# A change to a kernel

A Trainium2 kernel in raw Bass. Each change is traced through the code before it is run; then its result is given, and at the end why.

## The inputs

From the reference program:

~~~python
D_MODEL = 1024
BATCH = 1
SEQ = 512
DEPTH = 1
D_MIX = D_MODEL
DN_WIDTH = D_MIX // 2
DN_HEAD_K = 128
DN_HEAD_V = 128
DN_HEADS = DN_WIDTH // DN_HEAD_V
CONV_WIDTH = 4
CHUNK = 64
DF_WIDTH = D_MIX - DN_WIDTH
DF_HEAD_QK = 64
DF_HEAD_V = 2 * DF_HEAD_QK
DF_HEADS = DF_WIDTH // DF_HEAD_V
Q_BLOCK = 128
EPS = 1e-6
DN_QK = DN_HEADS * DN_HEAD_K
DN_V = DN_HEADS * DN_HEAD_V
DF_QK = DF_HEADS * 2 * DF_HEAD_QK
DF_V = DF_HEADS * DF_HEAD_V
COL_SIZES = (DN_QK, DN_QK, DN_V, DN_V, DN_HEADS, DN_HEADS, DF_QK, DF_QK, DF_V, DF_V)
IN_COLS = sum(COL_SIZES)
COL_OFFSETS = tuple(int(o) for o in np.cumsum(COL_SIZES)[:-1])
N_META = 16
D_FF = 2816
RET_HEADS = 4
RET_DK = 256
RET_DV = 512
RET_CHUNK = 128
ATT_HEADS = 8
ATT_DH = 128
IDX_HEADS = 8
IDX_DH = 64
TOPK_MAX = 256
DSA_QBLOCK = 32
ROPE_THETA = 10000.0
RET_QK = RET_HEADS * RET_DK
RET_V = RET_HEADS * RET_DV
ATT_W = ATT_HEADS * ATT_DH
IDX_Q = IDX_HEADS * IDX_DH
D_IN = sum(IN_SPLITS)
_drawn_inputs = setup_inputs
def setup_inputs(seed=0):
    out = dict(first_inputs(seed))
    for name, value in second_inputs(seed + 1).items():
        if name != "x":
            out[name + "_2"] = value
    return out
def setup_inputs(seed=0):
    import zlib
    import numpy as np
    out = dict(_drawn_inputs(seed))
    spreads = {}
    factors = {'q_gain': 2.765,
     'k_gain': 3.041,
     'lambda_q1': 8.0,
     'lambda_k1': 8.0,
     'lambda_k2': 21.64,
     'df_out_gain': 2.93,
     'ffn1_norm_2': 5.893,
     'mix_norm_2': 4.23,
     'ffn2_norm_2': 7.811,
     'final_norm_2': 8.269,
     'lambda_q2': 3.98}
    for name, (base, spread) in spreads.items():
        noise = np.random.default_rng([zlib.crc32(name.encode()), seed]).standard_normal(out[name].shape)
        drawn = base * np.exp(spread * noise) if base else spread * noise
        out[name] = __import__('jax').numpy.asarray(drawn.astype(out[name].dtype))
    for name, factor in factors.items():
        out[name] = (out[name] * factor).astype(out[name].dtype)
    return out
~~~

## The kernel

This version passes the check below. Parts that the changes do not touch are left out, as marked.

~~~python
from contextlib import ExitStack
import numpy as np
import concourse.bass as bass
from concourse import mybir
F32 = mybir.dt.float32
F32R = mybir.dt.float32r
ALU = mybir.AluOpType
ACT = mybir.ActivationFunctionType
AX = mybir.AxisListType
P = 128
D = 1024
KD = D // P
T = 512
M = 16
TT = M + T
HALF = TT // 2
TQ = slice(M, TT)
NQ = T // P
# ... lines 19 to 25 left out
DF_STEPS = DF_H * NQ
CH = 64
# ... lines 28 to 39 left out
RING = 4
LO_PIECES = 4
# ... lines 42 to 60 left out
        for key in aside_results(point):
# ... lines 62 to 110 left out
        for key, blocks in done_beside(s):
            add(key, blocks)
    for key, blocks in done_beside(IX_STEPS):
# ... lines 114 to 119 left out
        for key, blocks in filled(2 * s):
# ... lines 121 to 123 left out
        for key, blocks in filled(2 * s + 1):
# ... lines 125 to 167 left out
def norms_after(j):
    return (2 * (j - 9), 2 * (j - 9) + 1) if j >= 9 else ()
POINTS = 18
ASIDE_DENSE = [("dqk", 0), ("dqk", 4)] + [("dz", j) for j in range(4)] + [("dv", 1)] + \
    [("dqk", j + c) for j in range(1, 4) for c in (0, 4)] + [("z", j) for j in range(4)]
DF_START = 2 * POINTS
SHARE = [2, 2, 1] + [1, 2] * 5 + [1, 2, 2, 2, 2]
FIRST_POINT = -2
STRETCHES = [(8, -2, -2), (6, -1, -1), (82, 0, 38), (16, 39, 46), (16, 47, 54), (32, 55, 70)]
LAST_POINT = DF_START + 2 * (DF_STEPS - 1) + 8
def aside_units():
    return [(key, u) for key in ASIDE_DENSE for u in range(32 if key[0] == "dv" else 8)]
def dense_points():
    units, points = aside_units(), []
    for count, first, last in STRETCHES:
# ... lines 183 to 188 left out
    assert len(points) == len(units)
# ... lines 190 to 194 left out
def aside_blocks(p):
    ends = [at for at, (key, u) in zip(DENSE_POINTS, ASIDE_UNITS) if u % 8 == 7]
    return sum(at < p for at in ends)
# ... lines 198 to 205 stand in the diff
    p = dense_done(("dqk", i)) + 1
    return p + 1 if (p + 1) % POINTS == POINTS - 1 else p
def norm_at(p, stage):
    return [i for i in range(8) if norm_point(i) + stage == p]
def df_at(p, late):
    s, odd = divmod(p - DF_START, 2)
    s -= late
    return s if 0 <= s < DF_STEPS else None
def aside_results(p):
    keys = [k for key in ASIDE_DENSE if dense_done(key) == p for k in ([("dv", 0), key] if key[0] == "dv" else [key])]
# ... lines 216 to 224 left out
SQUARES_VECTOR = 4
WARMING = 4
ATT_STEPS = ATT_H * NQ
PAIR_STEPS = 2 * NQ
# ... lines 229 to 237 left out
def att_head(s):
    pair, j, _ = att_step(s)
# ... lines 240 to 246 left out
    for key, _ in projection_keys(g):
# ... lines 248 to 257 left out
def done_beside(s):
    units, keys = beside(s), dict(projection_keys(0))
    last = {u[0]: u for u in projection_units(0)}
    return [(u[0], keys[u[0]]) for u in units if u == last[u[0]]]
def fill_places():
    units, complete = {}, {}
    for g in range(ATT_H // 2):
        todo = projection_units(g + 1)
        cost, places, before = sum(u[3] for u in todo), 2 * PAIR_STEPS, 0
        for u in todo:
            at = 2 * PAIR_STEPS * g + before * places // cost
# ... lines 269 to 279 left out
PLACE = {}
FREE = {}
_bank, _count, _main, _delta, _first = {}, {}, 1, 0, 0
for _key, _ in RESULTS:
# ... lines 284 to 287 left out
    elif _key in ASIDE_DENSE:
        _p = {("dv", 1): (2, 2), ("dqk", 4): (0, 1), ("dz", 1): (0, 1), ("dz", 3): (0, 1), ("dqk", 5): (2, 1)}.get(_key, (4, 1))
    elif _key in [("ho", i) for i in LATE_HEADS]:
# ... lines 291 to 293 left out
    elif _key[0] in ("qkv", "ab", "ab_t"):
# ... lines 295 to 301 left out
    elif _key in (("rq", 0, 0), ("rq", 0, 1)):
        _p = (_key[2], 1)
    elif _key[0] in ("aq", "ak", "av", "AS", "AP", "AV"):
# ... lines 305 to 318 left out
    elif _key[0] in ("PT", "PV"):
# ... lines 320 to 328 left out
BLOCK = {}
# ... lines 330 to 332 left out
    BLOCK[_key] = _b
# ... lines 334 to 336 left out
    elif _key[0] in ("dv", "rv"):
        READY[_key] = ("used", _b + 4)
    elif _key[0] in ("hn", "ho"):
# ... lines 340 to 344 left out
BLOCKS = _b
BLOCKS_PADDED = -(-BLOCKS // RING) * RING
CONST = {}
def constants():
# ... lines 349 to 364 left out
    out, at = [], 0
    for name, m in parts.items():
        CONST[name] = (at, at + m.shape[1])
# ... lines 368 to 370 left out
N_CONST = constants().shape[1]
CAUSAL = CONST["causal"][0]
N_KEPT = CONST["causal"][1]
# ... lines 374 to 399 left out
class Own:
    def __init__(self, engine, sem):
        self.engine, self.sem, self.count, self.last = engine, sem, 0, None
    def own(self, ins):
        self.count += 1
        ins.then_inc(self.sem, 1)
        self.last = (self.sem, self.count)
    def sig(self, ins, sem, value):
        ins.then_inc(sem, 1)
        self.last = (sem, value)
    def sync(self):
        self.engine.wait_ge(*self.last)
def build(nc, w_dram, x_dram, meta_dram, const_dram, small_dram, rot_dram, dec_dram, out_dram):
    with ExitStack() as ctx:
        def sb(name, shape, dt=F32, scope=ctx):
            return scope.enter_context(nc.sbuf_tensor(name, shape, dt))
        def sem(name):
            return ctx.enter_context(nc.semaphore(name))
        w_raw = [sb(f"w_raw{i}", [P, 1024]) for i in range(RING)]
# ... lines 419 to 427 stand in the diff
        psum = [ctx.enter_context(nc.psum_tensor(f"slot{i}", [P, 1024], F32)) for i in range(SLOTS)]
        with ExitStack() as scope:
            x_hi = sb("x_hi", [P, KD, TT], F32R, scope)
            x_lo = sb("x_lo", [P, KD, TT], F32R, scope)
        with ExitStack() as scope:
            att_hi = sb("att_hi", [P, ATT_H, T], F32R, scope)
            att_lo = sb("att_lo", [P, ATT_H, T], F32R, scope)
        with ExitStack() as scope:
            relu = [sb(f"relu{i}", [P, 2, T], F32, scope) for i in range(2)]
        with ExitStack() as scope:
            yr = sb("yr", [P, KD, T], F32, scope)
            y_hi = sb("y_hi", [P, 4, T], F32R, scope)
            y_lo = sb("y_lo", [P, 4, T], F32R, scope)
        sb("x_area", [P, 2, KD * TT])
        with ExitStack() as scope:
            fb = lambda name, shape, dt=F32, scope=scope: sb(name, shape, dt, scope)
# ... lines 444 to 449 stand in the diff
                mixed_lo = fb("mixed_lo", [P, KD, T], F32R, after)
            state0 = fb("state", [P, 4, P])
            work = [fb(f"dn_{name}", [P, 4, P]) for name in DN_WORK[:-2]]
            work += [x[:, 0:T].rearrange("p (h c) -> p h c", h=4) for x in xt]
            Sx = [[fb(f"score{i}{c}", [P, T]) for c in range(2)] for i in range(2)]
            Pm = [Sx[i][0] for i in range(2)]
            PTs = fb("prob_t", [P, T])
            sz = qkv[:, 4:12, 0:2 * P].rearrange("p (a j) t -> p a j t", a=2)
            mx = [fb(f"mx{i}", [P, 2]) for i in range(2)]
            sums_ = [fb(f"sum{i}", [P, 2]) for i in range(2)]
            ab = fb("ab", [P, NQ, 8])
            tA = fb("tA", [P, NQ, 4])
            tB = fb("tB", [P, NQ, 4])
            beta = fb("beta", [P, NQ, 4])
            g = fb("g", [P, NQ, 4])
            g_chunk = fb("g_chunk", [P, 2, NQ, 4])
            nea = fb("nea", [P, 4])
            sm = fb("sm", [P, 4, NQ, 4])
# ... lines 468 to 473 stand in the diff
            f_lo = sb("f_lo", [P, KF, TT], F32R, scope)
        with ExitStack() as mix:
            mb = lambda name, shape, dt=F32, scope=mix: sb(name, shape, dt, scope)
            x2_hi = mb("x2_hi", [P, KD, TT], F32R)
            x2_lo = mb("x2_lo", [P, KD, TT], F32R)
            with ExitStack() as scope:
# ... lines 480 to 522 left out
        s_small = sem("small_loaded")
        s_const = sem("const_loaded")
# ... lines 525 to 527 left out
        s_hi = sem("w_hi_made")
        s_half = sem("first_half_block_loaded")
        s_halfhi = sem("first_half_block_hi_made")
        s_warm = sem("warming_tile_set")
        s_lo = sem("w_lo_made")
        s_used = sem("w_block_used")
        s_res = sem("result_ready")
        s_evac = {p: sem(f"evac_bank{p[0]}_{p[1]}") for p in sorted({(a, b) for a, b, _ in PLACE.values()})}
# ... lines 536 to 541 stand in the diff
        s_rsd = sem("rs_used")
        s_xt = sem("xt_made")
        s_uhi = sem("unscaled_x_hi_made")
        s_ulo = sem("unscaled_x_lo_made")
# ... lines 546 to 584 left out
        rv_lo, rvm = y_lo, const[:, CAUSAL:N_KEPT]
        rst_lo = y_hi[:].rearrange("p a c -> p (a c)")
        def ret_scores(buffer, kt):
# ... lines 588 to 593 stand in the diff
            return halves(slot(key)[:])[:, :, 0:HALF]
        def evac_in(key, g):
            s_, v = evac_at(key)
            return s_, v + g
# ... lines 598 to 603 stand in the diff
        def wait_result(eng, key):
            kind, value = READY[key]
            eng.wait_ge({"used": s_used, "summed": s_sqd, "result": s_res}[kind], value)
        def evac_at(key):
            bank, n, count = PLACE[key]
            return s_evac[bank, n], count
        def wait_evac(eng, key):
            eng.wait_ge(*evac_at(key))
        def slot(key):
            bank, n, _ = PLACE[key]
# ... lines 614 to 617 left out
        def heads(ap):
            return ap.rearrange("p (h c) -> p h c", h=4)
# ... lines 620 to 623 left out
        def _(sp):
# ... lines 625 to 631 left out
            sp.dma_start(const[:, CAUSAL:N_KEPT], const_dram[:, CAUSAL:N_KEPT]).then_inc(s_small, 16)
            sp.dma_start(const1[:], const_dram[:, N_KEPT:N_CONST]).then_inc(s_small, 16)
            sp.dma_start(h[:, :, 0:M], meta_dram).then_inc(s_small, 16)
            with sp.Fori(1, BLOCKS_PADDED // RING) as i:
                for j in range(RING):
                    sp.wait_ge(s_lo, i * (RING * LO_PIECES) + LO_PIECES * (j + 1 - RING))
# ... lines 638 to 642 left out
        def _(act):
            A = Own(act, s_a)
            made = {"w": 0, "sq": 0, "rs": 0, "x": 0, "table": None}
            def w_split(upto):
                while made["w"] < min(upto + 1, BLOCKS_PADDED):
# ... lines 648 to 651 left out
                    nc.scalar.activation(w_hi[b % RING][:], w_raw[b % RING][:], ACT.Copy).then_inc(s_hi, 1)
                    made["w"] += 1
            def ahead(key, blocks=1):
# ... lines 655 to 670 stand in the diff
                if made["table"] != LN_EXP:
                    nc.scalar.preload_act_table_set(LN_EXP)
                    made["table"] = LN_EXP
# ... lines 674 to 676 left out
                if w == T:
                    src, dst = slot(key)[:, 0:T], rs0 if key == ("norm", 0) else rs[r % 2][:, 0:T]
                else:
                    src = slot(key)[:].rearrange("p (a c) -> p a c", a=2)[:, :, 0:HALF]
                    dst = rs[r % 2][:].rearrange("p (a c) -> p a c", a=2)
# ... lines 682 to 692 left out
            def copy_out(key, dst, func=ACT.Copy, w=T):
                wait_result(act, key)
                src = slot(key)[:, 0:w] if w != TT else ps_all(key)
                A.sig(nc.scalar.activation(halves(dst) if w == TT else dst, src, func), *evac_at(key))
            def ffn(i, c0):
# ... lines 698 to 701 left out
                act.wait_ge(s_sqd, made["sq"] - KD)
                def w_next(b, g, per):
# ... lines 704 to 706 left out
                    nc.scalar.activation(w_hi[b % RING][:], w_raw[b % RING][:], ACT.Copy).then_inc(s_hi, 1)
                made["table"] = None
                def pair(g, first):
                    for j in range(2):
# ... lines 711 to 714 left out
                        nc.scalar.activation(square[j][:, 0:width], square[j][:, 0:width], ACT.Silu).then_inc(s_fsilu, 1)
                        w_next(b0 + 2 * (first + j) + 1, g, 4)
                        act.wait_ge(s_xt, g * 2 + (m0 + first + j + 1))
                        nc.scalar.activation(f_hi[:, g * 2 + (first + j), c0:TT], xt[j][:, c0:TT], ACT.Copy).then_inc(s_xhi, 1)
# ... lines 719 to 725 left out
                if i == 1:
                    for j in range(KD + 1):
                        if j < KD:
                            w_split(b1 + 3 * j + RING - 1)
                        if j:
                            wait_evac(act, ("down", i, j - 1))
                            nc.scalar.activation(x_hi[:, j - 1, :], h[:, j - 1, :], ACT.Copy, scale=sml("mix_gain", j - 1)).then_inc(s_uhi, 1)
                        if j < KD:
                            w_split(b1 + 3 * j + 2 + RING - 1)
                else:
                    for j in range(KD - 1):
                        w_split(b1 + 3 * j + 3 + RING - 1)
                        act.wait_ge(s_acc, SQUARES_BEFORE_LAST + 2 * j + 1)
                        nc.scalar.activation(h[:, j, TQ], h[:, j, TQ], ACT.Copy, scale=sml("final_gain", j)).then_inc(s_gained, 1)
# ... lines 740 to 748 left out
            act.dma_start(const[:, 0:CAUSAL], const_dram[:, 0:CAUSAL]).then_inc(s_const, 16)
# ... lines 750 to 752 left out
            for k in range(KD):
                if k % 2 == 0:
                    act.wait_ge(s_x[k // 2], 16)
                nc.scalar.activation(mixed_hi[:, k, :], h[:, k, TQ], ACT.Copy, scale=sml("norm_gain", k)).then_inc(s_uhi, 1)
                if k == 0:
                    act.wait_ge(s_half, 16)
                    nc.scalar.activation(w_hi[0][:, 0:512], w_raw[0][:, 0:512], ACT.Copy).then_inc(s_halfhi, 1)
                elif k == 1:
                    act.wait_ge(s_raw[0], 16)
                    nc.scalar.activation(w_hi[0][:, 512:1024], w_raw[0][:, 512:1024], ACT.Copy).then_inc(s_hi, 1)
                    made["w"] = 1
                elif k == KD - 1:
                    w_split(2)
# ... lines 766 to 771 stand in the diff
            srcs = [qkv[:, j, :] for j in range(8)]
            for j in range(8):
                key = ("qkv", j)
                ahead(key)
                wait_evac(act, key)
                A.sig(nc.scalar.activation(qkv[:, j, :], qkv[:, j, :], ACT.Silu), s_silu, j + 1)
                if j >= 3:
                    x_high(1, j - 3, M)
            ahead(("qkv", 8))
            x_high(1, 5, M)
            A.sync()
            squares(srcs[0:2])
            for j in range(9, 13):
                ahead(("qkv", j) if j < 12 else ("ab",))
                for i in norms_after(j):
                    rsqrt(("hn", i), 1.0, T)
                    squares(srcs[i + 2:i + 3])
# ... lines 789 to 794 stand in the diff
            A.sync()
            A.own(nc.scalar.activation(tA[:], tA[:], ACT.Ln, bias=1.0))
            A.sig(nc.scalar.activation(nea[:], sml("a_log", 0, 4), ACT.Exp), s_da, 1)
            made["table"] = None
            for j in range(8, 12):
                A.own(nc.scalar.activation(qkv[:, j, :], qkv[:, j, :], ACT.Silu))
            w_split(BLOCK[ASIDE_DENSE[0]] + RING - 1)
# ... lines 802 to 809 left out
            def aside():
# ... lines 811 to 814 left out
                for key in ASIDE_DENSE:
                    if dense_done(key) == p:
                        name, j = key
                        if name == "dv":
                            for i in range(2):
                                wait_result(act, ("dv", i))
# ... lines 821 to 824 left out
                        src, dst = slot(key)[:, 0:T], (dsz if name == "dz" else dqk)[:, j % 8, :]
                        if name == "z":
                            src, dst = src.rearrange("p (a t) -> p a t", a=2), sz[:, :, j, :]
# ... lines 828 to 881 left out
            for n in range(NQ):
# ... lines 883 to 894 left out
                A.sig(nc.scalar.activation(u[:].rearrange("p h c -> p (h c)"), slot(("u", n))[:, 0:T], ACT.Copy), *evac_at(("u", n)))
                for _ in range(4):
                    aside()
                wait_result(act, ("o", n))
                A.sig(nc.scalar.activation(qkv[:, 0:4, n * P:n * P + P], heads(slot(("o", n))[:, 0:T]), ACT.Copy), *evac_at(("o", n)))
                aside()
# ... lines 901 to 909 stand in the diff
            rsqrt(("ho", 7), 1.0 / P, T)
            made["table"] = None
            for j in range(4):
# ... lines 913 to 928 left out
            def rotate(key, half, w, heads=None):
# ... lines 930 to 933 left out
                else:
                    act.wait_ge(s_sqd, made["sq"] - KD)
# ... lines 936 to 946 left out
            for j in range(4):
# ... lines 948 to 950 left out
                if j == 0:
                    act.wait_ge(s_turned, TURNED[("ik",)])
                    nc.scalar.activation(ik[0:64, :], ik[64:128, :], ACT.Copy).then_inc(s_ik, 1)
            def pack(at):
                for c, part in ((0, x2_hi), (16, x2_hi), (32, x2_lo)):
                    nc.scalar.activation(xm[:, :, c:c + 16], part[:, :, at:at + 16], ACT.Copy).then_inc(s_xm, 1)
# ... lines 957 to 1024 left out
            act.wait_ge(s_used, BLOCK[("av", ATT_H // 2 - 1, 1)] + 2)
# ... lines 1026 to 1035 left out
            for hd in range(RET_H):
# ... lines 1037 to 1039 left out
                for j in range(1 if hd else 2, 4):
# ... lines 1041 to 1044 left out
                    dst = square[j % 2][:, 0:T] if j < 2 else square[j % 2][:]
# ... lines 1046 to 1109 left out
        def _(dve):
            V = Own(dve, s_v)
            made = {"rs": 0, "x": 0, "acc": 0}
            def split(makers, c0=0, k0=0, hi=x_hi, lo=x_lo, ks=None):
                d0 = c0 if hi is x_hi else 0
                ks = ks or range(k0, k0 + len(makers))
                def low(m, k):
                    dve.wait_ge(s_xhi, m + 1)
                    V.sig(nc.vector.tensor_tensor(lo[:, k, d0:], xt[m % 2][:, c0:TT],
                                                  hi[:, k, d0:].bitcast(F32), ALU.subtract), s_xlo, m + 1)
# ... lines 1120 to 1140 left out
                V.sig(nc.vector.tensor_tensor(dst[0:8, 0:T], slot(key)[0:8, 0:T], scale[0:8], ALU.mult), s_few, {"ab": 1, "iw": 2}[name])
# ... lines 1142 to 1147 left out
            for k in range(KD):
# ... lines 1149 to 1151 left out
                nc.vector.scalar_tensor_tensor(mixed_lo[:, k, :], h[:, k, TQ], sml("norm_gain", k), mixed_hi[:, k, :].bitcast(F32),
                                               ALU.mult, ALU.subtract).then_inc(s_ulo, 1)
                if 0 <= k - 3 < SQUARES_VECTOR:
                    V.own(nc.vector.tensor_tensor(squares0[k - 3], h[:, k - 3, TQ], h[:, k - 3, TQ], ALU.mult))
            for k in range(1, KD):
                if k >= SQUARES_VECTOR:
                    dve.wait_ge(s_sq, k + 1 - SQUARES_VECTOR)
# ... lines 1159 to 1218 left out
            dve.wait_ge(s_small, 48)
# ... lines 1220 to 1317 left out
            for n in range(NQ):
# ... lines 1319 to 1381 left out
                for c in range(2):
# ... lines 1383 to 1388 left out
                    last = i == 2 * NQ - 1
# ... lines 1390 to 1404 left out
            def head_out(i):
                def maker(dst, m):
                    src = qkv[:, i, :] if i < 4 else dqk[:, i - 4, :] if i in HO_POINT else dst
# ... lines 1408 to 1416 left out
                    if i < 4:
                        src, dst = (x.rearrange("p (a t) -> p a t", a=2) for x in (src, dst))
# ... lines 1419 to 1449 left out
            def ffn(i, c0):
# ... lines 1451 to 1453 left out
                norm = rs[r % 2][:, 0:TT - c0]
                b0, m0 = BLOCK[("gate", i, 0)], made["x"]
                wide, f0 = c0 == 0, (i - 1) * KF
                def pair(g, first):
                    for j in range(2):
# ... lines 1459 to 1473 left out
                        nc.vector.tensor_tensor(f_lo[:, g * 2 + f, c0:TT], xt[j][:, c0:TT],
                                                f_hi[:, g * 2 + f, c0:TT].bitcast(F32), ALU.subtract).then_inc(s_xlo, 1)
# ... lines 1476 to 1486 left out
                def down(key, j, c, hw):
# ... lines 1488 to 1490 left out
                    src = slot(key)[:, 0:hw]
                    if hw == TT:
                        hh, src = halves(hh), ps_all(key)
# ... lines 1494 to 1506 left out
                for j in range(KD - 1 if i == 2 else KD):
                    down(("down", i, j), j, 0, w)
                    if i == 1:
                        dve.wait_ge(s_uhi, KD + j + 1)
                        nc.vector.scalar_tensor_tensor(x_lo[:, j, :], h[:, j, :], sml("mix_gain", j), x_hi[:, j, :].bitcast(F32),
                                                       ALU.mult, ALU.subtract).then_inc(s_ulo, 1)
# ... lines 1513 to 1517 left out
                def out_part(a, i):
                    k0, k1 = OUT_PARTS[i]
                    part = h[:, k0:k1, M + a * 256:M + a * 256 + 256]
                    norm = rs[0][:, a * 256:a * 256 + 256]
# ... lines 1522 to 1543 left out
            def rotated(key, table, dst, w, rows=slice(0, P)):
# ... lines 1545 to 1547 left out
                src = slot(key)[:, 0:T] if w == T else ps_all(key)
# ... lines 1549 to 1678 left out
            for hd in range(RET_H):
# ... lines 1680 to 1738 left out
                def ret_out(d):
                    def maker(dst, m):
# ... lines 1741 to 1743 left out
                        src = ret_y[:, d, :]
# ... lines 1745 to 1774 left out
        def _(pe):
            done = {"sq": 0, "acc": 0}
            def begin(key):
                for last in FREE[key]:
                    wait_evac(pe, last)
                return slot(key)
            def mm(out, lhsT, rhs, start, stop):
                return nc.tensor.matmul(out, lhsT, rhs, start=start, stop=stop)
            def mm3(out, a, b, start, stop):
# ... lines 1784 to 1801 stand in the diff
                done["acc"] += 2 * n
                pe.wait_ge(s_acc, done["acc"])
                if w == T:
                    m = mm(ps[:, 0:T], K("ones"), square[1][:, 0:T], True, True)
                else:
                    for a in range(2):
                        m = mm(ps[:, a * 512:a * 512 + HALF], K("ones"), square[1][:, a * HALF:a * HALF + HALF], True, True)
                m.then_inc(s_res, 1)
            def dense(key, parts, x=(x_hi, x_lo), made_before=None, order=range(KD), made=s_xlo):
                ps = begin(key)
                b = BLOCK[key]
                if b:
                    pe.wait_ge(s_lo, LO_PIECES * (b + 1))
                w = (w_hi[b % RING], w_lo[b % RING])
                for i, k in enumerate(order):
                    if made_before is not None:
                        pe.wait_ge(made, made_before + i + 1)
                    if b == 0:
                        pe.wait_ge(s_lo, k * LO_PIECES // KD + 1)
# ... lines 1821 to 1825 left out
            ALL = [(0, 0, HALF), (512, HALF, TT)]
            pe.wait_ge(s_warm, 1)
            for _ in range(WARMING):
                mm(slot(("norm", 0))[:, 0:T], square[0][:, 0:P], square[0][:, 0:T], True, True)
            unscaled = (mixed_hi, mixed_lo)
# ... lines 1831 to 1842 stand in the diff
                for n in range(NQ):
                    m = nc.tensor.transpose(ps[:, n * 8:n * 8 + 8], src[0:8, n * P:n * P + P], const[0:8, 0:8])
# ... lines 1845 to 1854 stand in the diff
            def four(key, f):
                ps = begin(key)
                for hd in range(4):
                    m = f(ps[:, hd * P:hd * P + P], hd)
                m.then_inc(s_res, 1)
            point = [FIRST_POINT]
            def aside():
                p = point[0]
                point[0] += 1
                for key, u in [unit for at, unit in zip(DENSE_POINTS, ASIDE_UNITS) if at == p]:
                    if u == 0:
                        begin(key)
# ... lines 1867 to 1869 left out
                    if u % 8 == 0:
                        pe.wait_ge(s_lo, LO_PIECES * (b + 1))
                    w = (w_hi[b % RING], w_lo[b % RING])
                    if key[0] == "dv":
                        k, n = divmod(u, 4)
                        tk, ww = slice(M + n * P, M + n * P + P), slice(k % 2 * 512, k % 2 * 512 + 512)
                        m = mm3(slot(("dv", n // 2))[:, n % 2 * 512:n % 2 * 512 + 512], (x_hi[:, k, tk], x_lo[:, k, tk]),
                                (w[0][:, ww], w[1][:, ww]), k == 0, k == KD - 1)
                    else:
                        k = u
                        m = mm3(slot(key)[:, 0:T], (w[0][:, k * P:k * P + P], w[1][:, k * P:k * P + P]),
                                (x_hi[:, k, TQ], x_lo[:, k, TQ]), k == 0, k == KD - 1)
# ... lines 1882 to 1891 stand in the diff
                if s is not None:
                    j, n = s // NQ, s % NQ
                    ps = begin(("S", j, n))
                    for c in range(2):
                        r = slice(64 * c, 64 * c + 64)
                        m = mm(ps[:, c * 512:c * 512 + (n + 1) * P], dqk[r, j, n * P:n * P + P], dqk[r, 4 + j, 0:(n + 1) * P], True, True)
                    m.then_inc(s_res, 1)
                e = df_at(p, 2)
                if e is not None:
# ... lines 1901 to 1905 left out
                    m.then_inc(s_res, 1)
                e = df_at(p, 3)
                if e is not None:
                    j, n, i = e // NQ, e % NQ, e % 2
                    wait_evac(pe, ("PT", j, n))
                    ps = begin(("PV", j, n))
                    for kt in range(n + 1):
                        m = mm(ps[:, 0:P], dv[:, kt, j * P:j * P + P], PTs[:, kt * P:kt * P + P], kt == 0, kt == n)
                    m.then_inc(s_res, 1)
            aside()
            pe.wait_ge(s_dn, 1)
            ps = begin(("sm",))
            for i, name in enumerate(("tri", "suffix")):
                mm(ps[:, 4 * NQ * i:4 * NQ * (i + 1)], K(name), g[:].rearrange("p n h -> p (n h)"), True, True)
            m = mm(ps[:, 8 * NQ:16 * NQ], K("ones"), g_chunk[:].rearrange("p c n h -> p (c n h)"), True, True)
            m.then_inc(s_res, 1)
            aside()
            for n in range(NQ):
                tok = slice(n * P, n * P + P)
                pe.wait_ge(s_dn, dnv("gB", n))
                four(("gcb", n), lambda o, hd: nc.tensor.transpose(o, gB[:, hd, :], K("ident")))
                four(("N0", n), lambda o, hd: mm(o, qkv[:, 4 + hd, tok], qkv[:, 4 + hd, tok], True, True))
                four(("A0", n), lambda o, hd: mm(o, qkv[:, 4 + hd, tok], qkv[:, hd, tok], True, True))
# ... lines 1929 to 1931 left out
                four(("U0", n), lambda o, hd: nc.tensor.transpose(o, Tm[:, hd, :], K("ident")))
# ... lines 1933 to 1955 left out
                for c in range(2):
# ... lines 1957 to 1964 left out
                    if c:
                        pe.wait_ge(s_dn, dnv("qg", n))
                        ps = begin(("o", n))
                        for hd in range(4):
                            mm(ps[:, hd * P:hd * P + P], vnew[:, hd, :], AT[:, hd, :], hd == 0, False)
                            for e in range(1 if n == 0 else 0, 2):
                                at = hd * P + e * CH
                                m = mm(ps[:, at:at + CH], state[e][:, hd, :], qg[:, hd, e * CH:e * CH + CH], False, (hd, e) == (3, 1))
                        m.then_inc(s_res, 1)
# ... lines 1974 to 1978 left out
            def out_part(j, first, last):
                key, b = ("wo", j), BLOCK[("wo", j)]
                if first == 0:
                    begin(key)
                    pe.wait_ge(s_lo, LO_PIECES * (b + 1))
                w = (w_hi[b % RING], w_lo[b % RING])
                for i in range(first, last):
                    k = HEADS_OUT[i]
                    pe.wait_ge(s_xlo, KD + i + 1)
                    m = mm3(slot(key)[:, 0:T], (w[0][:, k * P:k * P + P], w[1][:, k * P:k * P + P]),
                            (mixed_hi[:, k, :], mixed_lo[:, k, :]), i == 0, i == KD - 1)
# ... lines 1990 to 1996 stand in the diff
                out_part(j, 3, KD)
            for j in range(4, KD):
                out_part(j, 0, KD)
            def ffn(i, parts):
                wide = len(parts) == 2
                b0 = BLOCK[("gate", i, 0)]
                x0 = xlo[0]
                xlo[0] += KD + KF
                def pair(g, first):
                    for j in range(4):
# ... lines 2007 to 2012 left out
                        pe.wait_ge(s_lo, g * (4 * LO_PIECES) + LO_PIECES * (b + 1))
# ... lines 2014 to 2027 left out
                def down(j, g, key, parts, used=True, beside=None):
# ... lines 2029 to 2033 left out
                    for q in range(3):
# ... lines 2035 to 2037 left out
                        pe.wait_ge(s_lo, g * (12 * LO_PIECES) + LO_PIECES * (b + 1))
# ... lines 2039 to 2048 left out
                if i == 1:
                    with pe.Fori(0, 2) as g:
                        for j in range(4):
                            down(j, g, ("down", i, j), parts)
                    return
                for j in range(KD - 1):
                    down(j, 0, ("down", i, j), parts)
                middle = M + T // 2
                def half_sum(a, last):
                    ps = begin(("norm", 4 + a)) if not last else slot(("norm", 4 + a))
                    pe.wait_ge(s_acc, SQUARES_BEFORE_LAST + 2 * (KD - 1) + (a + 1 if last else 0))
                    m = mm(ps[:, 0:256], K("ones"), square[0 if last else 1][:, a * 256:a * 256 + 256], not last, last)
                    if last:
                        m.then_inc(s_res, 1)
                def beside():
                    half_sum(0, False)
                    half_sum(1, False)
                    half_sum(0, True)
                down(KD - 1, 0, ("down", i, "first half"), [(0, M, middle)], False).then_inc(s_res, 1)
                down(KD - 1, 0, ("down", i, KD - 1), [(0, middle, TT)], True, beside)
                half_sum(1, True)
            def few_rows(out, k, w):
                low = lambda: mm(out[0:M], xm[:, k, 0:M], w[1], False, False)
# ... lines 2072 to 2075 left out
            def wide(keys):
                sl = [begin(k) for k in keys]
                b = BLOCK[keys[-1]]
                for i in range(4):
                    pe.wait_ge(s_lo, LO_PIECES * (b + i + 1))
# ... lines 2081 to 2100 left out
            def att_out(j, first, last):
                key, b = ("ao", j), BLOCK[("ao", j)]
                if first == 0:
                    begin(key)
                    pe.wait_ge(s_lo, LO_PIECES * (b + 1))
# ... lines 2106 to 2112 left out
            def unit(key, n, k, _):
# ... lines 2114 to 2116 left out
                if key[0] != "av":
# ... lines 2118 to 2120 left out
                    if k == 0:
                        begin(key)
                        pe.wait_ge(s_lo, LO_PIECES * (b + 1))
# ... lines 2124 to 2132 left out
                if n == 0:
                    pe.wait_ge(s_lo, LO_PIECES * (b + 1))
# ... lines 2135 to 2144 left out
                if (n, k) == (NQ - 1, KD - 1):
                    m.then_inc(s_res, 1)
# ... lines 2147 to 2149 left out
            for s in range(IX_STEPS):
# ... lines 2151 to 2156 left out
                m.then_inc(s_res, 1)
# ... lines 2158 to 2163 left out
            for s in range(ATT_STEPS + 2):
                if s < ATT_STEPS:
# ... lines 2166 to 2172 left out
                    m.then_inc(s_res, 1)
                for piece in FILL.get(2 * s, []):
                    unit(*piece)
                if 1 <= s <= ATT_STEPS:
# ... lines 2177 to 2183 left out
                    m.then_inc(s_res, 1)
                for piece in FILL.get(2 * s + 1, []):
                    unit(*piece)
                if s >= 2:
# ... lines 2188 to 2197 left out
                    m.then_inc(s_res, 1)
# ... lines 2199 to 2201 left out
            for hd in range(RET_H):
# ... lines 2203 to 2209 left out
                for kt in range(NQ + 1):
# ... lines 2211 to 2216 left out
                    m.then_inc(s_res, 1)
# ... lines 2218 to 2222 left out
                for d in range(4):
# ... lines 2224 to 2229 left out
                    m.then_inc(s_res, 1)
# ... lines 2231 to 2234 left out
                for j in range(KD):
# ... lines 2236 to 2238 left out
                    pe.wait_ge(s_lo, LO_PIECES * (b + 1))
# ... lines 2240 to 2244 left out
                    m.then_inc(s_used if j % 2 else s_res, 1)
# ... lines 2246 to 2252 left out
        @block.gpsimd
        def _(pool):
            def low(j, p):
# ... lines 2256 to 2268 stand in the diff
                        low(j, p)
def stream(inp):
    z = np.zeros
    w_in, w_out = inp["w_in"][0], inp["w_out"][0]
    blocks = []
    def cols(w):
        k = w.shape[0]
        w = w.reshape(k // P, P, w.shape[1]).transpose(1, 0, 2)
# ... lines 2277 to 2281 left out
    for at in (o[0], o[1], o[2]):
# ... lines 2283 to 2287 left out
    for name, j in ASIDE_DENSE:
        if name == "dv":
            wide(w_in[:, o[8]:o[9]])
        else:
            at = {"dqk": o[6], "dz": o[9], "z": o[3]}[name] + j * P
# ... lines 2293 to 2387 left out
~~~

## The check

Each version is built for the chip and then run in the instruction-level simulator with its race detector on. The run must end, and the outputs must be finite and agree with the reference within bounds. A version can fail by a data race, a semaphore race, a deadlock, NaN or inf, wrong values, a read of memory that it has not written, or a refusal by the build. The simulator fills memory that was never written with NaN and refuses most reads of bytes that still belong to an earlier tile. The race detector takes semaphore waits and drains, with what follows from them, as order. Queue order serves between TensorE's matmuls and transposes, except in the row-tile case below; on another engine it does not order a compute instruction's write after an earlier compute instruction's read, whatever the distance. It also counts as data races, when nothing orders them, two engines on one PSUM bank and 32-partition quadrant, reads included; two matmuls from different row tiles of one tiling mode into one bank and quadrant; and two Pool instructions in which different Q7 cores both read or both write the same 16 partitions, the cores being counted from each operand's start partition. A wait on an engine's compute instruction covers its earlier compute instructions. Most reads of SBUF or PSUM bytes last written under another tensor's name are refused, padding included.

## Change 1, to the kernel above

~~~diff
--- before.py
+++ after.py
@@ -198,8 +198,10 @@
 for _j in range(4):
     assert dense_done(("dqk", 4 + _j)) + 5 < DF_START + 8 * _j
 assert dense_done(("dv", 1)) + 1 < DF_START
-HO_POINT = {**{n: POINTS * (n + 1) + 2 for n in range(NQ - 1)}, **{4 + j: DF_START + 8 * j + 15 for j in range(3)}}
+HO_POINT = {0: POINTS + 2, 1: 61, 2: 64, **{4 + j: DF_START + 8 * j + 15 for j in range(3)}}
 LATE_HEADS = [3, 7]
+HEAD_SUMS = 8
+SPLIT_SUMS = 2 * HEAD_SUMS + 8 - len(LATE_HEADS)
 SILU_POINT = {23 + 2 * j: j for j in range(4)}
 HEADS_OUT = [4, 5, 6, 0, 1, 2, 3, 7]
 def norm_point(i):
@@ -419,9 +421,13 @@
         w_hi = [sb(f"w_hi{i}", [P, 1024], F32R) for i in range(RING)]
         w_lo = [sb(f"w_lo{i}", [P, 1024], F32R) for i in range(RING)]
         h = sb("h", [P, KD, TT])
+        with ExitStack() as scope:
+            const_r = sb("const_r", [P, N_KEPT], F32R, scope)
         const = sb("const", [P, N_KEPT])
         small = sb("small", [P, N_SMALL])
         eps = sb("eps", [P, 1])
+        with ExitStack() as scope:
+            square_r = sb("square_r", [P, 2, TT], F32R, scope)
         square = [sb(f"square{i}", [P, TT]) for i in range(2)]
         rs = [sb(f"rs{i}", [P, TT]) for i in range(2)]
         xt = [sb(f"xt{i}", [P, TT]) for i in range(2)]
@@ -444,6 +450,8 @@
             qkv = fb("qkv", [P, 12, T])
             dsz = fb("dsz", [P, 4, T])
             dqk = fb("dqk", [P, 8, T])
+            with ExitStack() as after:
+                dv_r = fb("dv_r", [P, NQ, T], F32R, after)
             dv = fb("dv", [P, NQ, T])
             with ExitStack() as after:
                 mixed_hi = fb("mixed_hi", [P, KD, T], F32R, after)
@@ -468,6 +476,8 @@
             esm = fb("esm", [P, 4, NQ, 4])
             cb = fb("cb", [P, NQ, 4])
             lamt = fb("lamt", [P, 8])
+            with ExitStack() as after:
+                const1_r = fb("const1_r", [P, N_CONST - N_KEPT], F32R, after)
             const1 = fb("const1", [P, N_CONST - N_KEPT])
         with ExitStack() as scope:
             f_hi = sb("f_hi", [P, KF, TT], F32R, scope)
@@ -536,6 +546,8 @@
         s_eps = sem("eps_set")
         s_sq = sem("square_made")
         s_sqd = sem("square_used")
+        s_sqlo = sem("square_lo_made")
+        s_ones = sem("ones_rounded")
         s_acc = sem("squares_added")
         s_fsilu = sem("ffn_silu_made")
         s_rs = sem("rs_made")
@@ -588,6 +600,11 @@
             at = sum(RET_WIDTHS[:kt])
             return buffer[:, at:at + RET_WIDTHS[kt]]
         rs0, squares0 = dsz[:, 0, :], [dqk[:, k, :] for k in range(KD)]
+        def square_pair(n):
+            if n < HEAD_SUMS:
+                at = 2 * (n % 2)
+                return dv_r[:, at, :], dv[:, at + 1, :], dv_r[:, at + 1, :]
+            return square_r[:, 0, 0:T], square[1][:, 0:T], square_r[:, 1, 0:T]
         def halves(ap):
             return ap.rearrange("p (a c) -> p a c", a=2)
         def ps_all(key):
@@ -598,6 +615,9 @@
         def K(name):
             a, b = CONST[name]
             return const[:, a:b] if b <= N_KEPT else const1[:, a - N_KEPT:b - N_KEPT]
+        def K_rounded(name):
+            a, b = CONST[name]
+            return const_r[:, a:b] if b <= N_KEPT else const1_r[:, a - N_KEPT:b - N_KEPT]
         def sml(name, j=0, w=1):
             a = SMALL[name][0] + j
             return small[:, a:a + w]
@@ -655,16 +675,23 @@
                 w_split(BLOCK[key] + blocks - 1 + RING - 1)
             def squares(srcs):
                 for src in srcs:
-                    q = made["sq"]
-                    if q >= KD + 2:
-                        act.wait_ge(s_sqd, q - KD - 1)
-                    w = src.shape[-1]
-                    nc.scalar.activation(square[q % 2][:, 0:w], src, ACT.Square).then_inc(s_sq, 1)
+                    n = made["sq"] - KD
+                    if n > HEAD_SUMS:
+                        act.wait_ge(s_sqd, n)
+                    elif 2 <= n < HEAD_SUMS:
+                        act.wait_ge(s_sqd, n - 1)
+                    shape = heads if len(src.shape) == 3 else lambda ap: ap
+                    hi, exact, _ = square_pair(n)
+                    A.own(nc.scalar.activation(shape(exact), src, ACT.Square))
+                    nc.scalar.activation(shape(hi), src, ACT.Square).then_inc(s_sq, 1)
                     made["sq"] += 1
             def squares_chunk(n):
-                q = made["sq"]
-                act.wait_ge(s_sqd, q - KD - 1)
-                nc.scalar.activation(heads(square[q % 2][:, 0:T]), qkv[:, 0:4, n * P:n * P + P], ACT.Square).then_inc(s_sq, 1)
+                squares([qkv[:, 0:4, n * P:n * P + P]])
+            def late_square(i, src):
+                n = made["sq"] - KD
+                act.wait_ge(s_sqd, n - LATE_HEADS.index(i))
+                dst = square[LATE_HEADS.index(i)][:, 0:T]
+                nc.scalar.activation(heads(dst) if len(src.shape) == 3 else dst, src, ACT.Square).then_inc(s_sq, 1)
                 made["sq"] += 1
             def rsqrt(key, scale, w):
                 r = made["rs"]
@@ -766,6 +793,8 @@
             for k in range(SQUARES_VECTOR, KD):
                 nc.scalar.activation(squares0[k], h[:, k, TQ], ACT.Square).then_inc(s_sq, 1)
             made["sq"] = KD
+            act.wait_ge(s_const, 16)
+            nc.scalar.activation(K_rounded("ones"), K("ones"), ACT.Copy).then_inc(s_ones, 1)
             act.wait_ge(s_eps, 1)
             rsqrt(("norm", 0), 1.0 / D, T)
             made["table"] = None
@@ -789,6 +818,8 @@
                 if j < 11:
                     x_high(1, j - 3, M)
             w_split(BLOCK[ASIDE_DENSE[0]] + RING - 2)
+            act.wait_ge(s_small, 48)
+            nc.scalar.activation(K_rounded("ones64"), K("ones64"), ACT.Copy).then_inc(s_ones, 1)
             act.wait_ge(s_g, 1)
             A.own(nc.scalar.activation(tA[:], tA[:], ACT.Exp, scale=-1.0))
             A.own(nc.scalar.activation(beta[:], ab[:, :, 0:4], ACT.Exp, scale=-1.0))
@@ -901,9 +932,9 @@
             while point[0] < LAST_POINT:
                 aside()
             A.sync()
-            squares_chunk(3)
+            late_square(3, qkv[:, 0:4, 3 * P:T])
             wait_evac(act, ("PV", DF_H - 1, NQ - 1))
-            squares([dqk[:, 3, :]])
+            late_square(7, dqk[:, 3, :])
             rsqrt(("ho", 3), 1.0 / P, T)
             for i in (4, 5, 6):
                 x_high(1, i, M, mixed_hi)
@@ -1784,18 +1815,19 @@
                 mm(out, a[0], b[0], start, False)
                 mm(out, a[1], b[0], False, False)
                 return mm(out, a[0], b[1], False, stop)
-            def sums(key, n, w, ones="ones"):
+            def sums(key, ones="ones"):
                 ps = begin(key)
-                for i in range(n):
-                    q = done["sq"]
-                    pe.wait_ge(s_sq, KD - SQUARES_VECTOR + q + 1)
-                    if w == T:
-                        m = mm(ps[:, 0:T], K(ones), square[q % 2][:, 0:T], i == 0, i == n - 1)
-                    else:
-                        for a in range(2):
-                            m = mm(ps[:, a * 512:a * 512 + HALF], K(ones), square[q % 2][:, a * HALF:a * HALF + HALF], i == 0, i == n - 1)
-                    m.then_inc(s_sqd, 1)
-                    done["sq"] += 1
+                n = done["sq"]
+                if n < SPLIT_SUMS:
+                    pe.wait_ge(s_sqlo, n + 1)
+                    hi, _, lo = square_pair(n)
+                    mm(ps[:, 0:T], K_rounded(ones), hi, True, False)
+                    m = mm(ps[:, 0:T], K_rounded(ones), lo, False, True)
+                else:
+                    pe.wait_ge(s_sq, KD - SQUARES_VECTOR + n + 1)
+                    m = mm(ps[:, 0:T], K(ones), square[n - SPLIT_SUMS][:, 0:T], True, True)
+                m.then_inc(s_sqd, 1)
+                done["sq"] += 1
                 assert READY[key] == ("summed", done["sq"])
             def total(key, n, w):
                 ps = begin(key)
@@ -1831,12 +1863,12 @@
             for j in range(12):
                 dense(("qkv", j), [(0, 0, T)], unscaled, made_before=0 if j == 0 else None, made=s_ulo)
                 if j == 1:
-                    pe.wait_ge(s_const, 16)
+                    pe.wait_ge(s_ones, 1)
                     pe.wait_ge(s_acc, 1)
                     mm(begin(("norm", 0))[:, 0:T], K("ones"), squares0[0], True, True).then_inc(s_res, 1)
                     done["acc"] = 1
                 for i in norms_after(j):
-                    sums(("hn", i), 1, T)
+                    sums(("hn", i))
             def few_t(name, count, src):
                 pe.wait_ge(s_few, count)
                 ps = begin((name + "_t",))
@@ -1845,10 +1877,10 @@
                 m.then_inc(s_res, 1)
             dense(("ab",), [(0, 0, T)], unscaled)
             for i in norms_after(12):
-                sums(("hn", i), 1, T)
+                sums(("hn", i))
             few_t("ab", 1, xt[0])
             pe.wait_ge(s_xlo, KD)
-            pe.wait_ge(s_small, 48)
+            pe.wait_ge(s_ones, 2)
             pe.wait_ge(s_df, 1)
             ps = begin(("lam",))
             mm(ps[:, 0:2], K("ones")[0:64], lamt[0:64, 0:2], True, True).then_inc(s_res, 1)
@@ -1882,10 +1914,10 @@
                     if u % 8 == 7:
                         m.then_inc(s_used, 1)
                 for i in norm_at(p, 1):
-                    sums(("hn", 8 + i), 1, T, "ones64")
+                    sums(("hn", 8 + i), "ones64")
                 for i, first in HO_POINT.items():
                     if p == first + 1:
-                        sums(("ho", i), 1, T)
+                        sums(("ho", i))
                 if p < DF_START or (p - DF_START) % 2:
                     return
                 s = df_at(p, 0)
@@ -1990,7 +2022,7 @@
                 if last == KD:
                     m.then_inc(s_used, 1)
             for i in LATE_HEADS:
-                sums(("ho", i), 1, T)
+                sums(("ho", i))
             for j in range(4):
                 out_part(j, 0, 3)
             for j in range(4):
@@ -2256,13 +2288,35 @@
                 piece = slice(p * 1024 // LO_PIECES, (p + 1) * 1024 // LO_PIECES)
                 nc.gpsimd.tensor_tensor(w_lo[j][:, piece], w_raw[j][:, piece], w_hi[j][:, piece].bitcast(F32),
                                         ALU.subtract).then_inc(s_lo, 1)
-            pool.wait_ge(s_halfhi, 1)
-            for j in range(RING):
-                for p in range(LO_PIECES):
-                    if j or p == LO_PIECES // 2:
-                        pool.wait_ge(s_hi, j + 1)
-                    low(j, p)
-            with pool.Fori(1, BLOCKS_PADDED // RING) as i:
+            made = {"w": 0, "sq": 0}
+            def lows(upto):
+                while made["w"] <= upto:
+                    b = made["w"]
+                    for p in range(LO_PIECES):
+                        if (b, p) == (0, 0):
+                            pool.wait_ge(s_halfhi, 1)
+                        elif p == (0 if b else LO_PIECES // 2):
+                            pool.wait_ge(s_hi, b + 1)
+                        low(b % RING, p)
+                    made["w"] += 1
+            def square_lows(count):
+                for _ in range(count):
+                    n = made["sq"]
+                    hi, exact, lo = square_pair(n)
+                    pool.wait_ge(s_sq, KD - SQUARES_VECTOR + n + 1)
+                    nc.gpsimd.tensor_tensor(lo, exact, hi.bitcast(F32), ALU.subtract).then_inc(s_sqlo, 1)
+                    made["sq"] += 1
+            lows(BLOCK[("qkv", 8)] + RING - 1)
+            square_lows(2)
+            for j in range(9, 13):
+                lows(BLOCK[("qkv", j) if j < 12 else ("ab",)] + RING - 1)
+                square_lows(sum(i + 2 < HEAD_SUMS for i in norms_after(j)))
+            for p in range(FIRST_POINT, LAST_POINT):
+                lows(BLOCK[ASIDE_DENSE[0]] + aside_blocks(p + 1) + RING - 1)
+                square_lows(len(norm_at(p, -1)) + sum(p == first - 1 for first in HO_POINT.values()))
+            assert made["sq"] == SPLIT_SUMS
+            lows(-(-made["w"] // RING) * RING - 1)
+            with pool.Fori(made["w"] // RING, BLOCKS_PADDED // RING) as i:
                 for j in range(RING):
                     pool.wait_ge(s_hi, i * RING + (j + 1))
                     for p in range(LO_PIECES):
~~~

### Trace

1. Hunks in order.
 - `HO_POINT`: heads 1 and 2 move to points 61 and 64. `HEAD_SUMS = 8`, and `SPLIT_SUMS = 16 + 8 - 2 = 22`.
 - Allocation: `const_r`, `square_r`, `dv_r` and `const1_r`, each in a scope closed just before `const`, `square0/1`, `dv` and `const1`.
 - New semaphores `s_sqlo` and `s_ones`, and helpers `square_pair` and `K_rounded`.
 - ACT: `squares` writes an exact square and a rounded one; `late_square` is new; two rounding copies of the ones matrices increment `s_ones`.
 - PE: `sums` issues two F32R matmuls for n < 22; `s_ones` waits replace the `s_const` and `s_small` waits.
 - Pool: a static list of `lows` and `square_lows`, then the loop over the remaining blocks.

2. Addresses. `const_r` is `[P, N_KEPT]` F32R in a scope that closes before `const = sb("const", [P, N_KEPT])`. Both have 4-byte elements and the same width, so `const` takes the bytes that `const_r` gave back. The same holds for `dv_r`/`dv` and `const1_r`/`const1`. `square_r` is `[P, 2, TT]` over two `[P, TT]` tensors, TT = 528, that is 2112 bytes each; a multiple of 32 bytes, so row 1 falls on `square[1]`. The SBUF total does not grow.

3. Square pair, n = 0. ACT writes exact into `dv[:, 1, :]` and hi into `dv_r[:, 0, :]`. Pool reads `dv` row 1 and `dv_r` row 0 (bitcast, same name), then writes `dv_r` row 1. PE reads `dv_r` rows 0 and 1. Every read uses the name of the last write. Is exact finished when Pool reads? Pool waits on `s_sq`, incremented by the following ACT instruction, and a wait on an instruction covers its earlier ones. That closes it.

4. Reuse of the pair. n = 2 returns to rows 0 and 1 and waits for `s_sqd >= 1`, which follows sum 0. n = 7 waits for 6, which covers n = 5. n = 8 has no new wait and moves to `square_r`. Earlier printed PE use of `square[0]` is the warming before `norm 0`; ACT has since waited for `s_sqd` 6 at n = 7, later on PE's queue. n = 9 waits for 9, n = 21 for 21, right for a single pair.

5. Late sums. For i = 3, n = 22 waits for 22 - 0 = 22 and writes `square[0]`. For i = 7, n = 23 waits for 23 - 1 = 22 and writes `square[1]`. PE reads `square[n - 22]`, indices 0 and 1, after `s_sq >= 4 + n + 1`. `s_sq` counts KD - 4 = 4 from `squares0`, then one per square. The counts agree, and these reads are under the name `square`.

6. Could Pool's order hang? Its first stage is `lows(BLOCK[("qkv", 8)] + 3)` and two squares. ACT does `ahead(("qkv", 8))`, which splits to the same block, then `squares(srcs[0:2])`. For j = 9, ACT splits with `ahead(("qkv", 9))` and makes two more squares; Pool takes `lows` to the same index and `square_lows(2)`, since i = 0, 1 give 2, 3 < 8. j = 10 and 11 give two each, reaching 8. j = 12 gives i = 6, 7, so none. Eight in all, with no printed cycle. In the aside stage ACT's emissions are partly left out; Pool adds 8 normalised heads and 6 `HO_POINT` entries, 8 + 14 = 22, meeting its assert.

7. Operands. Both operands of each split matmul are F32R written by ACT or Pool with F32R output. Pool touches SBUF only. `heads` reshapes exact and hi for the three-dimensional sources; their free size is 4 * 128 = 512. These are legal in the lines shown.

8. Removed waits. `pe.wait_ge(s_const, 16)` became `s_ones >= 1`, and ACT waits for `s_const` before that copy. `s_small, 48` became `s_ones >= 2`, preceded on ACT by the wait for 48. The orders carry over.

9. Who last writes the bytes of "ones"? ACT runs `activation(K_rounded("ones"), K("ones"), ACT.Copy).then_inc(s_ones, 1)`. Its source is read under `const`, filled by DMA, which is fine. Its destination is `const_r[:, a:b]`, the same byte range a:b by step 2. After it the bytes were last written under `const_r`. If "ones" were in the second part, `const1_r` over `const1` would give the same relation.

10. Who reads them next? PE, after `pe.wait_ge(s_ones, 1)` and `pe.wait_ge(s_acc, 1)`, issues `mm(begin(("norm", 0))[:, 0:T], K("ones"), squares0[0], True, True)`. `K` is unchanged: `return const[:, a:b] if b <= N_KEPT else const1[...]`. It reads bytes under `const` whose last writer is `const_r`. Could the two be one name by way of a bitcast? No: they are separate `nc.sbuf_tensor` allocations, unlike `hi.bitcast(F32)`. Does any printed line rewrite `const` under its own name in between? The DMAs into `const[:, 0:CAUSAL]` and `const[:, CAUSAL:N_KEPT]` are each issued once. The first is complete before the ACT copy by the `s_const` wait. If "ones" lay in the second, a later landing would be unordered with the copy, but the kept wait on `s_const` points to the first.

11. The value would be harmless: 1.0 rounds to itself. The check nevertheless refuses most reads of bytes last written under another tensor's name, whatever the value. The read is forced after the write by `s_ones`, so no schedule avoids it. Later reads have the same trouble: `K("ones")[0:64]` for `lam`, `K("ones")` for `sm`, in `total`, the late sums and `half_sum`. `ones64` is printed only through `K_rounded` in `sums`.

12. Weighing. Square pairs, semaphore counts and Pool's order hold in the printed lines. The certain fault is the `norm 0` matmul, early in the run and before any split sum. The forecast is a refused read of bytes belonging to another tensor. What remains uncertain is the exact placement by the allocator and the lines left out.

Verdict before the run: it reads memory that it has not written, or goes out of bounds (chance of passing: 17 in 100).

### Result

The version read memory that it had not written, or went out of bounds.

~~~text
RuntimeError: Attempt to read data for sbuf tensor const (id: 20) accessed memory that's potentially conflicting with
  - const_r (line 417, 
~~~

## Trying a fix

Steps 9 to 11 found this fault. The message's tensor `const` (id 20) is the read side and `const_r` (line 417) the conflicting side; the rest is cut off. A repair must name rounded ones as `const_r` or `const1_r` at every `K` read, leaving both ACT sources raw.

~~~diff
--- before.py
+++ after.py
@@ -613,5 +613,7 @@
             s_, v = evac_at(key)
             return s_, v + g
-        def K(name):
+        def K(name, loaded=False):
+            if name in ("ones", "ones64") and not loaded:
+                return K_rounded(name).bitcast(F32)
             a, b = CONST[name]
             return const[:, a:b] if b <= N_KEPT else const1[:, a - N_KEPT:b - N_KEPT]
@@ -795,5 +797,5 @@
             made["sq"] = KD
             act.wait_ge(s_const, 16)
-            nc.scalar.activation(K_rounded("ones"), K("ones"), ACT.Copy).then_inc(s_ones, 1)
+            nc.scalar.activation(K_rounded("ones"), K("ones", True), ACT.Copy).then_inc(s_ones, 1)
             act.wait_ge(s_eps, 1)
             rsqrt(("norm", 0), 1.0 / D, T)
@@ -820,5 +822,5 @@
             w_split(BLOCK[ASIDE_DENSE[0]] + RING - 2)
             act.wait_ge(s_small, 48)
-            nc.scalar.activation(K_rounded("ones64"), K("ones64"), ACT.Copy).then_inc(s_ones, 1)
+            nc.scalar.activation(K_rounded("ones64"), K("ones64", True), ACT.Copy).then_inc(s_ones, 1)
             act.wait_ge(s_g, 1)
             A.own(nc.scalar.activation(tA[:], tA[:], ACT.Exp, scale=-1.0))
~~~

Every printed `K("ones")` read then goes through the name that last wrote the bytes, as an F32 view of the value 1.0, and no address, count or semaphore changes. PE's first such read follows `s_ones` 1. The risk is a left-out line that slices these columns from `const` or `const1` directly or reads them before the copy, or a second fault hidden by the early stop. A pass is more likely than not. Chance of passing: 73 in 100.

The patched version passed the check.

The pass confirms the name conflict as the cause of the stop and shows no second fault in the simulator; the patched version was not run on a chip. The patch only quiets the check: addresses, data and order stay the same, and nothing is given up. The `"ones64"` branch was not tested alone, and no printed read needs it, since `K("ones64")` is printed only as the ACT source, which bypasses it with `True`. Naming the `const_r` view at each PE read would serve too. The try's "A repair must name" is too strict: rounded ones kept in bytes of their own would leave the `K` reads valid as they stand, for more SBUF.

## Why change 1 failed

The check's rule goes by the tensor name of the last write, and a `bitcast` keeps that name while a second `nc.sbuf_tensor` allocation over the same bytes does not. The message does not name the instruction; the norm 0 matmul is likely.

By the code only the checker objects, and a ones matrix should survive rounding. No run shows it on a chip. In the kernel before the change nothing printed wrote that block under a second name.

The trace in hindsight. Steps 9 to 11 decided it: the copy's destination, the read still made through `K`, and the forced order between them.
- Step 11 is false where it says "`ones64` is printed only through `K_rounded` in `sums`". The ACT copy also reads `K("ones64")` and writes `K_rounded("ones64")`. That read comes before its own write, so the finding stands.
- These counts of steps 5 and 6 hold: 8 + 8 + 6 = 22 split sums, late waits of 22 and 22, and 8 squares before the aside points.

Step 6's aside stage and step 4's other users of `square` rested partly on left-out lines. The patched version keeps both unchanged and passed, so it settles those doubts for the simulator. The trace named no second fault.

To carry over. When a change writes bytes through an overlaid tensor of another name, list every later read of those bytes and check that each one uses the name of the last write, even where the value is unchanged.
